# A change to a kernel

A Trainium2 kernel in raw Bass. Each change is traced through the code before it is run; then its result is given, and at the end why.

## The inputs

From the reference program:

~~~python
D_MODEL = 1024
BATCH = 1
SEQ = 512
DEPTH = 2
MIX_W = 768
XATT_HEADS = 4
XATT_DH = 64
XATT_W = XATT_HEADS * XATT_DH
MEM_LEN = 256
CONV_K = 3
ML_HEADS = 6
ML_DH = MIX_W // ML_HEADS
CHUNK = 128
D_IN_CONV = 3 * MIX_W + XATT_W
D_IN_MLSTM = 4 * MIX_W + 2 * ML_HEADS + XATT_W
N_CONV = (DEPTH + 1) // 2
N_MLSTM = DEPTH // 2
N_EXPERTS = 32
N_GROUPS = 8
EXPERTS_PER_GROUP = N_EXPERTS // N_GROUPS
TOP_K = 2
D_FF = 512
MOE_BLOCK = 128
ALPHA = (2.0 * DEPTH) ** 0.25
BETA = (8.0 * DEPTH) ** -0.25
LN_EPS = 1e-5
kernel_name = "hybrid_conv_mlstm_xattn_moe_deepnorm"
_drawn_inputs = setup_inputs
def setup_inputs(seed: int = 0) -> dict:
    key = jax.random.key(seed)
    ks = jax.random.split(key, 20)
    f32 = jnp.float32
    nrm = lambda k, s, sc: jax.random.normal(k, s, f32) * sc
    gate_i = nrm(ks[5], (N_MLSTM, ML_HEADS), 0.1)
    gate_f = jax.random.uniform(ks[6], (N_MLSTM, ML_HEADS), f32, 3.0, 6.0)
    return {
        "x": nrm(ks[0], (BATCH, SEQ, D_MODEL), 1.0),
        "mem": nrm(ks[1], (BATCH, MEM_LEN, D_MODEL), 1.0),
        "conv_w_in": nrm(ks[2], (N_CONV, D_MODEL, D_IN_CONV), D_MODEL ** -0.5),
        "conv_w": nrm(ks[3], (N_CONV, CONV_K, MIX_W), CONV_K ** -0.5),
        "mlstm_w_in": nrm(ks[4], (N_MLSTM, D_MODEL, D_IN_MLSTM), D_MODEL ** -0.5),
        "mlstm_gate_b": jnp.concatenate([gate_i, gate_f], axis=-1),
        "mlstm_norm_g": 1.0 + nrm(ks[7], (N_MLSTM, MIX_W), 0.02),
        "w_kv_mem": nrm(ks[8], (DEPTH, D_MODEL, 2 * XATT_W), D_MODEL ** -0.5),
        "w_out": nrm(ks[9], (DEPTH, MIX_W + XATT_W, D_MODEL), (MIX_W + XATT_W) ** -0.5 * BETA),
        "ln1_g": 1.0 + nrm(ks[10], (DEPTH, D_MODEL), 0.02),
        "ln1_b": nrm(ks[11], (DEPTH, D_MODEL), 0.02),
        "ln2_g": 1.0 + nrm(ks[12], (DEPTH, D_MODEL), 0.02),
        "ln2_b": nrm(ks[13], (DEPTH, D_MODEL), 0.02),
        "router_w": nrm(ks[14], (D_MODEL, N_EXPERTS), D_MODEL ** -0.5),
        "router_b": nrm(ks[15], (N_EXPERTS,), 0.01),
        "w_gate": nrm(ks[16], (DEPTH, N_EXPERTS, D_MODEL, D_FF), D_MODEL ** -0.5),
        "w_up": nrm(ks[17], (DEPTH, N_EXPERTS, D_MODEL, D_FF), D_MODEL ** -0.5),
        "w_down": nrm(ks[18], (DEPTH, N_EXPERTS, D_FF, D_MODEL), D_FF ** -0.5 * BETA),
    }
def setup_inputs(seed=0):
    import zlib
    import numpy as np
    out = dict(_drawn_inputs(seed))
    spreads = {}
    factors = {'mlstm_norm_g': 3.743}
    for name, (base, spread) in spreads.items():
        noise = np.random.default_rng([zlib.crc32(name.encode()), seed]).standard_normal(out[name].shape)
        drawn = base * np.exp(spread * noise) if base else spread * noise
        out[name] = __import__('jax').numpy.asarray(drawn.astype(out[name].dtype))
    for name, factor in factors.items():
        out[name] = (out[name] * factor).astype(out[name].dtype)
    return out
~~~

## The kernel

This version passes the check below. Parts that the changes do not touch are left out, as marked.

~~~python
import concourse.bass as bass
from concourse import mybir
from contextlib import ExitStack
import itertools
F32 = mybir.dt.float32
F32R = mybir.dt.float32r
BF16 = mybir.dt.bfloat16
I32 = mybir.dt.int32
U32 = mybir.dt.uint32
ALU = mybir.AluOpType
ACT = mybir.ActivationFunctionType
AX = mybir.AxisListType
P = 128
D_MODEL = 1024
SEQ = 512
DEPTH = 2
# ... lines 17 to 25 left out
N_EXPERTS = 32
N_GROUPS = 8
PER_GROUP = N_EXPERTS // N_GROUPS
D_FF = 512
ALPHA = (2.0 * DEPTH) ** 0.25
LN_EPS = 1e-5
TT = SEQ // P
KT = D_MODEL // P
MT = MEM_LEN // P
BLK = 64
RING = 3
W_UNIT = 4096
W_EXP = 3 * W_UNIT
UNITS = 3 * RING + 1
STREAM = [("gu", 0, 0), ("gu", 0, 1)]
for _e in range(1, N_EXPERTS):
    STREAM += [("gu", _e, 0), ("gu", _e, 1), ("dn", _e - 1, 0)]
STREAM += [("dn", N_EXPERTS - 1, 0)]
SLOTS = 128
BIG = 1e30
SMALLS = 352
# ... lines 47 to 53 stand in the diff
    def bind(self, eng):
        self.eng = eng
    def then(self, ins):
        ins.then_inc(self.sem, 1)
        self.n += 1
        self.eng.wait_ge(self.sem, self.n)
def build_trunk(nc, x, xT_in, memT_in, conv_slabs, conv_qm, mlstm_w_in, smalls, w_kv_mem, w_out,
                ln1_g, ln1_b, ln2_g, ln2_b, w_pack, out):
    ctx = ExitStack()
    with ctx:
        phase_sems = []
        def sb(name, shape, dt=F32, at=ctx):
            return at.enter_context(nc.sbuf_tensor(name, shape, dt))
        def sem(name, at=ctx):
# ... lines 68 to 78 left out
        x_sb = sb("x_sb", [P, TT, D_MODEL])
# ... lines 80 to 83 left out
        before = sb("before", [P, P], BF16)
        ones_bf = sb("ones_bf", [P, P], BF16)
# ... lines 86 to 88 left out
        zero_bf = sb("zero_bf", [P, 1], BF16)
# ... lines 90 to 95 left out
        stats, mv = sb("stats", [P, TT, 2, 6]), sb("mv", [P, TT, 4])
# ... lines 97 to 113 left out
        bank = [ctx.enter_context(nc.psum_tensor(f"bank{i}", [P, 512], F32)) for i in range(8)]
# ... lines 115 to 130 left out
        in_mem2 = sem("in_mem2")
        in_kv_half = [in_kv[1], sem("in_kv1_values")]
        in_unit = [None] * DEPTH
# ... lines 134 to 136 left out
        def unit(i):
            if i == 3 * RING:
                return xT[:, :, :].rearrange("p k s -> p (k s)")
            return ring[:, i * W_UNIT:(i + 1) * W_UNIT]
# ... lines 141 to 143 left out
            return unit(i).rearrange("p (f c d) -> p f c d", f=2, c=2)
        def load_unit(eng, l, n):
# ... lines 146 to 159 stand in the diff
        class Attention:
            def __init__(self, tag, at, qmT, kT, v, probs, probsT, vec):
                self.qmT, self.kT, self.v, self.probs, self.probsT = qmT, kT, v, probs, probsT
                self.top, self.total, self.inv = vec
                self.scored, self.maxed, self.exped, self.normed, self.turned, self.copied, self.valued, self.out = (
                    sem(f"att_{n}_{tag}", at) for n in ("scored", "maxed", "exped", "normed", "turned", "copied",
# ... lines 166 to 169 left out
            def pe(self, pe, step, p):
# ... lines 171 to 179 left out
                elif step == "T":
                    pe.wait_ge(self.normed, 2 * p + 2)
# ... lines 182 to 197 left out
            def dve(self, dve, step, p):
                if step == "S":
# ... lines 200 to 210 left out
                    for j in range(2):
                        dve.wait_ge(self.exped, 2 * p + j + 1)
                        dve_chain.then(nc.vector.reciprocal(self.inv[:, 4 * j:4 * j + 4], self.total[:, 4 * j:4 * j + 4]))
                        nc.vector.tensor_tensor(self.probs[:, 4 * j:4 * j + 4, :], self.probs[:, 4 * j:4 * j + 4, :],
                                                self.inv[:, 4 * j:4 * j + 4].unsqueeze(2).broadcast_to([P, TT, MEM_LEN]),
                                                ALU.mult).then_inc(self.normed, 1)
# ... lines 217 to 249 left out
        def conv_blocks(ph, pad, onehot, ln_rows):
# ... lines 251 to 284 left out
            pieces = [st for st in units if st[0] in ("cg", "xin", "bg", "qm")]
# ... lines 286 to 588 left out
        def out_blocks(l, ph, mem_l, pad, ln_rows, conv, xgT0, ln2_rows, xturned, xcopied, stored, indexed):
            s = lambda n: sem(f"p1_{n}_{l}", ph)
# ... lines 591 to 599 left out
            slot1, idx_f, most = own("slot1", TT, N_GROUPS), own("idx_f", N_GROUPS), own("most", 3)
            turned_x = [pad[:, 1024 * i:1024 * (i + 1)].rearrange("p (k s) -> p k s", k=KT) for i in range(2)]
            first_rows = pad[:, 2048:2560].rearrange("p (t j r) -> p t j r", t=TT, j=2)
# ... lines 603 to 605 left out
            in_ln, a_done, b_done, half_summed, summed = s("in_ln"), s("a"), s("b"), s("half_summed"), s("summed")
            turned, copied, routed, scaled_logit, scored = s("turned"), s("copied"), s("routed"), s("logit"), s("scored")
# ... lines 608 to 614 stand in the diff
            second_bank = lambda t: bank[3] if t == TT - 1 else bank[4 + t % 2]
            logits_of = lambda t: bank[t % 2][:, 0:N_EXPERTS]
            strips_of = lambda t: bank[t % 2][:, P:2 * P]
            pos_of = lambda t: bank[t % 2][:, POS_AT:POS_AT + PICKED]
            totals = CODE_BANK[:, POS_AT:POS_AT + PICKED]
            def out_sp(sp):
                if conv:
                    conv["taps_done"](sp)
                for row, dst in ((ln1_g, ln_g), (ln1_b, ln_b)):
                    sp.dma_start(dst[:, :], row[l].unsqueeze(0).broadcast_to([P, D_MODEL])).then_inc(in_ln, 16)
# ... lines 625 to 632 left out
                for t in range(TT - 1):
# ... lines 634 to 636 left out
                    sp.wait_ge(normed, t + 1)
                    sp.dma_start(x1_dram[l].rearrange("(t p h) d -> p t (h d)", t=TT, h=2)[:, t, :],
                                 x_sb[:, t, :]).then_inc(stored, 16)
                sp.wait_ge(b_done, TT)
# ... lines 641 to 646 stand in the diff
                    (w_hi, w_lo), (h_hi, h_lo) = ((a[:, k, :] for a in w_half[n]), (a[:, k, t * P:(t + 1) * P] for a in h_half))
                    for i, (a, b) in enumerate(((h_hi, w_hi), (h_lo, w_hi), (h_hi, w_lo))):
# ... lines 649 to 652 left out
                def rests(t):
                    if t == 2:
                        pe.wait_ge(summed, 1)
                    else:
                        pe.wait_ge(half_summed, t + 1)
# ... lines 658 to 662 left out
                def mains(t, ks, parts):
# ... lines 664 to 667 left out
                    if ks[-1] == KT - 1:
                        last.then_inc(b_done if w_half[1][0] in parts else rests_read, 1)
                def second(t, ks):
# ... lines 671 to 674 left out
                    if ks[-1] == KT - 1:
                        last.then_inc(b_done, 1)
                def turn(t, b):
                    if b == 0:
                        pe.wait_ge(half_summed, t + 1)
                    else:
                        pe.wait_ge(summed, t + 1)
# ... lines 682 to 689 left out
                def may_route(t, b):
                    pe.wait_ge(copied, 2 * t + b + 1)
                    if b == 0 and t < 2:
                        pe.wait_ge(half_summed, t + 1)
                    elif b == 0:
                        pe.wait_ge(first_marked, 2 * t - 2)
# ... lines 696 to 712 left out
                def count(t):
                    pe.wait_ge(chosen, t + 1)
                    for q in range(t + 1):
# ... lines 716 to 737 stand in the diff
                    for _ in range(6):
                        nc.tensor.matmul(bank[7][:, :], ones_bf[:, :], zero_bf[:, :].broadcast_to([P, 512]), start=True, stop=True)
# ... lines 740 to 778 left out
                route_strips(2)
                mains(3, range(3, 5), (w_hi,))
# ... lines 781 to 800 stand in the diff
                    for g in range(N_GROUPS):
                        at = (g * TT + t) * CODES
                        last = nc.tensor.matmul(CODE_BANK[:, at:at + CODES], onehot[:, t, g, :], slot_code[:, t, :],
                                                start=True, stop=True)
                for q in range(TT):
                    last = nc.tensor.matmul(totals, ones_bf[:, :], taken[:, q, :], start=(q == 0), stop=(q == TT - 1))
                last.then_inc(coded, 1)
            def out_act(act):
                def turned_in(t, b):
# ... lines 810 to 812 left out
                    nc.scalar.copy(turned_x[t % 2][:, 4 * b:4 * b + 4, :],
                                   T_BANK[b][:, :].rearrange("p (k s) -> p k s", k=4)).then_inc(copied, 1)
                def sqrt_next():
                    nc.scalar.activation(spare[:, :], eps_col[:, :], ACT.Sqrt)
                def strips_in(t):
                    act.wait_ge(routed, 2 * t + 1)
                    nc.scalar.copy(strips[:, :], strips_of(t)).then_inc(strips_out, 1)
# ... lines 820 to 825 left out
                for k in range(KT if conv else 6):
# ... lines 827 to 830 left out
                    nc.scalar.copy(h_half[0][:, k, :], headsT[:, k, :]).then_inc(hi_ready, 1)
                act.wait_ge(in_w_out[l], 16)
                for k in range(KT):
                    nc.scalar.copy(w_half[1][0][:, k, :], w_raw[1][:, k, :]).then_inc(hi_ready, 1)
                sqrt_next()
                turned_in(0, 0)
                for t in range(TT):
# ... lines 838 to 841 left out
                    if t < TT - 1:
                        strips_in(t)
# ... lines 844 to 858 stand in the diff
                def residual(o, t, n, done):
                    half = x_sb[:, t, n * 512:(n + 1) * 512]
                    V.scalar_tensor_tensor(half, half, ALPHA, o[:, :], ALU.mult, ALU.add).then_inc(done, 1)
                def finish_sum(t):
                    xt, m = x_sb[:, t, :], mv[:, t, :]
                    dve.wait_ge(b_done, t + 1)
                    residual(second_bank(t), t, 1, summed)
                    dve.wait_ge(summed, t + 1)
                    then(V.bn_stats(stats[:, t, 1, :], xt[:, 512:1024]))
                    V.bn_aggr(m[:, 0:2], stats[:, t, :, :]).then_inc(var_ready, 1)
# ... lines 869 to 874 left out
                def scale(t, z=slice(0, D_MODEL)):
                    V.scalar_tensor_tensor(x_sb[:, t, z], x_sb[:, t, z], mv[:, t, 2:3], ln_b[:, z], ALU.mult, ALU.add
                                           ).then_inc(normed, 1)
                def scale_logits(t):
# ... lines 879 to 882 left out
                    V.scalar_tensor_tensor(logit[:, :], logits_of(t), mv[:, t, 2:3],
                                           shares[:, 1, :], ALU.mult, ALU.add).then_inc(scaled_logit, 1)
# ... lines 885 to 903 left out
                def place(t):
# ... lines 905 to 908 left out
                    V.tensor_tensor(first_rows[:, t, :, :], pos1[:, t, 0:2].unsqueeze(2).broadcast_to([P, 2, BLK]),
                                    row1_of_block[:, :].unsqueeze(1).broadcast_to([P, 2, BLK]), ALU.is_equal).then_inc(first_marked, 1)
                    V.scalar_tensor_tensor(slot1[:, t, :], pos[:, N_EXPERTS:PICKED], 1.0, taken[:, t, N_EXPERTS:PICKED], ALU.add, ALU.mult
                                           ).then_inc(first_marked, 1)
# ... lines 913 to 926 left out
                V.tensor_reduce(part_shares[:, :, :], gw[:, :, :, :].rearrange("p m k e -> p m e k"), AX.X, ALU.add).then_inc(gw_ready, 1)
# ... lines 928 to 934 left out
                V.scalar_tensor_tensor(gw[:, 0, :, :], shares[:, 0, :].unsqueeze(1).broadcast_to([P, KT, N_EXPERTS]), -1.0 / D_MODEL,
                                       gw[:, 0, :, :], ALU.mult, ALU.add).then_inc(gw_ready, 1)
                for t in range(TT):
                    dve.wait_ge(half_summed, t + 1)
# ... lines 939 to 967 left out
                dve.wait_ge(first_marked, 2 * TT)
                for t in range(TT):
                    V.tensor_reduce(slot_code[:, t, 2:CODES], pos1[:, t, :].rearrange("p (g j) -> p j g", j=PER_GROUP), AX.X, ALU.max)
                    V.tensor_tensor(onehot[:, t, :, :], slot1[:, t, :].unsqueeze(2).broadcast_to([P, N_GROUPS, SLOTS]),
                                    row1_of_slot[:, :].unsqueeze(1).broadcast_to([P, N_GROUPS, SLOTS]),
                                    ALU.is_equal).then_inc(marked, 1)
                dve.wait_ge(coded, 1)
                codes = CODE_BANK[:, 0:N_GROUPS * TT * CODES].rearrange("p (g t c) -> p g t c", t=TT, c=CODES)
                then(V.tensor_reduce(idx_f[:, :], codes[:, :, :, 0:2], AX.XY, ALU.add))
                V.tensor_scalar(tok_of_slot[:, :], idx_f[:, :], -1.0, float(SEQ), ALU.mult, ALU.add).then_inc(indexed, 1)
                then(V.tensor_reduce(slot_pos[:, :, :], codes[:, :, :, 2:CODES].rearrange("p g t c -> p g c t"), AX.X, ALU.add))
                V.tensor_reduce(most[:, 0:1], totals[:, 0:N_EXPERTS], AX.X, ALU.max)
# ... lines 980 to 986 stand in the diff
            w = R0[:, 0:KT * slabs[0][1]].rearrange("p (k n) -> p k n", k=KT)
# ... lines 988 to 996 left out
        def expert_phase(l, mem_l):
            ph = ExitStack()
            ph.callback(end_phase)
            last_layer = l == DEPTH - 1
            with ph:
                s = lambda n: sem(f"{n}_{l}", ph)
# ... lines 1003 to 1020 left out
                picked, xturned, xcopied, gu_done, activated, hid_done = (
                    s("p2_" + n) for n in ("picked", "xturned", "xcopied", "gu_done", "activated", "hid_done"))
                hturned, hcopied, y_done, y_copied = (s("p2_" + n) for n in ("hturned", "hcopied", "y_done", "y_copied"))
                gates_split, gates_coded, gates_read, gated_ready, gturned, gcopied = (
                    s("p2_" + n) for n in ("gates_split", "gates_coded", "gates_read", "gated", "gturned", "gcopied"))
# ... lines 1026 to 1032 stand in the diff
                turned, copied, w1_hi = s("p3_turned"), s("p3_copied"), s("p3_w1_hi")
                kv_done, kv_copied = s("p3_kv_done"), s("p3_kv_copied")
                x2_split = s("p3_x2_split")
                X_BANK, H_BANK, GU_BANK, Y_BANK, ACC = bank[0], bank[1], bank[2:4], bank[4:6], bank[6:8]
                onehot, parts = mem_l["onehot"], mem_l["gate_parts"]
                x1_rows = x1_dram[l].rearrange("(s h) d -> s (h d)", h=2)
                to_rows = out[0] if last_layer else x2_dram
                LAST = N_EXPERTS - 1
                wkv = R2[:, 4096:8192].rearrange("p (h k n) -> p h k n", h=2, k=KT)
                memT = spent.rearrange("p (k m) -> p k m", k=KT)
                by_tile = lambda a, t, b: a[:, 4 * b:4 * b + 4, t * P:(t + 1) * P]
                turn_bank = lambda t, b: bank[(0, 6, 2, 4)[t] + b]
# ... lines 1045 to 1051 stand in the diff
                    def _(sp):
                        def unit_free(n):
                            kind, e, h = STREAM[n]
                            if kind == "gu":
                                sp.wait_ge(gu_done, 2 * e + h + 1)
                            else:
                                sp.wait_ge(y_done, e + 1)
                        def vacated(place):
                            unit_free(max(n for n in range(len(STREAM)) if PLACE[n % UNITS] == place))
                        if l == 0:
                            conv_sp(sp)
# ... lines 1063 to 1074 stand in the diff
                            at, _ = place_of("dn", e)
                            unit_free(len(STREAM) - 2 + i - UNITS)
                            for f, done in ((0, in_unit[l][at]), (1, last_dn[i])):
                                sp.dma_start(down_view(at)[:, f], w_pack[l, e, 2].rearrange("p (f c d) -> p f c d", f=2, c=2)[:, f]
                                             ).then_inc(done, 16)
                        if not last_layer:
# ... lines 1081 to 1084 left out
                            sp.dma_start(memT, memT_in.rearrange("p (k m) -> p k m", k=KT)).then_inc(in_mem2, 16)
# ... lines 1086 to 1090 left out
                        for i in range(3):
                            sp.wait_ge(scattered[i], 16 * len(range(i, N_GROUPS, 3)))
                        if not last_layer:
                            for t in range(TT):
                                sp.dma_start(x_sb[:, t, :], x2_dram[t * P:(t + 1) * P, :]).then_inc(back[t], 16)
# ... lines 1096 to 1098 left out
                    def _(pool):
# ... lines 1100 to 1110 left out
                        pool.wait_ge(xturned, 2)
                        for g in range(3):
                            gather(g)
                        pool.wait_ge(in_ln, 32)
                        for rows in (ln_g, ln_b):
# ... lines 1116 to 1121 stand in the diff
                                                         ).then_inc(scattered[g % 3], 16)
                            if g + 3 < N_GROUPS:
# ... lines 1124 to 1126 left out
                    def _(pe):
                        def turn_rows(k):
# ... lines 1129 to 1133 left out
                            pe.wait_ge(xcopied, k)
# ... lines 1135 to 1139 left out
                            last.then_inc(xturned, 1)
                        def gate_up(e, halves=(0, 1)):
                            if e >= 2:
                                pe.wait_ge(hid_done, e - 1)
                            for h in halves:
                                pe.wait_ge(xcopied, 2 * (e // 2) + h + 1)
                                unit_landed(pe, l, "gu", e, h)
                                gu = gate_up_view(place_of("gu", e, h)[0])
                                for c in range(4):
                                    for f in range(2):
# ... lines 1150 to 1161 stand in the diff
                            if e:
                                pe.wait_ge(hcopied, e)
# ... lines 1164 to 1177 left out
                        def down(e, halves=(0, 1)):
                            if halves == (1,):
                                pe.wait_ge(last_dn[e - LAST + 1], 16)
                            else:
                                unit_landed(pe, l, "dn", e)
                                pe.wait_ge(hcopied, e + 1)
                                if e >= 2:
                                    pe.wait_ge(y_copied, e - 1)
                            dn = down_view(place_of("dn", e)[0])
                            for f in halves:
                                for c in range(2):
                                    for n in range(2):
                                        last = nc.tensor.matmul(Y_BANK[e % 2][64 * n:64 * n + 64, :], hidT[e % 2][:, c, 64 * f:64 * f + 64],
                                                                dn[:, f, c, 512 * n:512 * n + 512],
                                                                start=(f == 0 and c == 0), stop=(f == 1 and c == 1))
                            if 1 in halves:
# ... lines 1194 to 1200 stand in the diff
                            elif j == 0:
                                pe.wait_ge(acc_read, g)
                            for n in range(2):
# ... lines 1204 to 1209 stand in the diff
                            for g in groups:
                                for t in range(TT):
                                    at = (g * TT + t) * 3 * PER_GROUP
                                    last = nc.tensor.matmul(ACC[0][:, at:at + 3 * PER_GROUP], onehot[:, t, g, :],
                                                            parts[:, t, :, :].rearrange("p q j -> p (q j)"), start=True, stop=True)
                            if N_GROUPS - 1 in groups:
                                last.then_inc(gates_coded, 1)
# ... lines 1217 to 1254 left out
                        if not last_layer:
                            def turn_back(t):
                                pe.wait_ge(back[t], 16)
                                if t == 0:
                                    pe.wait_ge(acc_read, N_GROUPS)
# ... lines 1260 to 1267 left out
                            pe.wait_ge(in_mem2, 16)
# ... lines 1269 to 1282 left out
                            for _ in range(40):
                                nc.tensor.matmul(turn_bank(0, 0)[:, 0:P], ones_bf[:, :], ones_bf[:, :], start=True, stop=True)
                    @block.scalar
                    def _(act):
# ... lines 1287 to 1290 left out
                            nc.scalar.activation(hid[e % 2][:, :], GU_BANK[e % 2][:, 0:256], ACT.Silu).then_inc(activated, 1)
                        def put_out(e):
# ... lines 1293 to 1299 stand in the diff
                                                 bias=eps_col[:, :]).then_inc(std_ready, 1)
                        if l == 0:
                            conv_act(act)
                            act.wait_ge(const_ready, 2)
                        out_act(act)
# ... lines 1305 to 1313 left out
                        if not last_layer:
                            for i in range(4):
                                act.wait_ge(kv_done, i + 1)
                                nc.scalar.copy((kmT if i < 2 else vm)[:, i % 2, :], bank[2 + i][:, 0:256]).then_inc(kv_copied, 1)
# ... lines 1318 to 1323 left out
                            for t in range(TT):
                                for b in range(2):
                                    act.wait_ge(turned, 2 * t + b + 1)
                                    nc.scalar.copy(by_tile(x2_half[0], t, b), in_bank(t, b)).then_inc(copied, 1)
                    @block.vector
                    def _(dve):
# ... lines 1330 to 1332 left out
                        def mark_rows(g):
                            if g == 0:
                                dve.wait_ge(stored, 16 * TT)
                                dve.wait_ge(xturned, 2)
                            if g >= 2:
                                dve.wait_ge(xturned, 4 * (g - 1))
# ... lines 1339 to 1349 left out
                        def copy_gates(q):
                            dve.wait_ge(gturned, q + 1)
                            dve.wait_ge(hturned, 2 * q + 2)
                            if q >= 2:
                                dve.wait_ge(combined, 2 * q - 2)
                            V.tensor_copy(gateT[q % 2], H_BANK[:, 2 * P:4 * P].rearrange("p (j r) -> p j r", j=2)).then_inc(gcopied, 1)
                        def rows_in(k):
                            q, h = k // 2, k % 2
                            dve.wait_ge(xturned, k + 1)
# ... lines 1359 to 1361 left out
                            V.tensor_copy(xgT[q % 2][:, 4 * h:4 * h + 4, :], o[:, :].rearrange("p (c r) -> p c r", c=4)).then_inc(xcopied, 1)
# ... lines 1363 to 1365 left out
                        def hidden_in(e):
                            dve.wait_ge(hturned, e + 1)
                            if e >= 2:
                                dve.wait_ge(y_done, e - 1)
# ... lines 1370 to 1382 stand in the diff
                            if g == 0:
                                dve.wait_ge(ln_spread, 2)
# ... lines 1385 to 1387 left out
                            V.scalar_tensor_tensor(x, x, m[:, 2:3], ln_b, ALU.mult, ALU.add).then_inc(normed, 1)
# ... lines 1389 to 1396 left out
                        dve.wait_ge(gates_coded, 1)
                        V.tensor_reduce(slot_gate[:, :, :], ACC[0][:, 0:N_GROUPS * TT * 3 * PER_GROUP].rearrange(
                            "p (g t j) -> p g j t", t=3 * TT, j=PER_GROUP), AX.X, ALU.add).then_inc(gates_read, 1)
# ... lines 1400 to 1407 left out
                        for e in range(2, N_EXPERTS):
# ... lines 1409 to 1416 left out
                            if j == 0 and g + 1 < N_GROUPS:
                                mark_rows(g + 1)
# ... lines 1419 to 1424 stand in the diff
                            for j in range(3):
                                V.memset(by_k(w1_half[0][0])[:, :, 32 * j + ML_HEADS:32 * j + 32].bitcast(F32), 0.0)
                            for i in range(W1_EARLY):
                                dve.wait_ge(w1_hi, i + 1)
                                for g, (part, of) in enumerate(first_slab_weights(i)):
# ... lines 1430 to 1438 left out
        def later_blocks(l, ph, x1_rows, to_rows, ln_g, ln_b, scattered, acc_read):
            s = lambda n: sem(f"later_{n}_{l}", ph)
# ... lines 1441 to 1452 left out
            gated_ready, xturned, xcopied, gu_done, activated, hid_done = (
                s(n) for n in ("gated", "xturned", "xcopied", "gu_done", "activated", "hid_done"))
            hturned, hcopied, y_done, y_copied, gturned, gcopied = (
                s(n) for n in ("hturned", "hcopied", "y_done", "y_copied", "gturned", "gcopied"))
            combined, added, in_gu1, in_dn1, gated_half, code_summed = (
                s(n) for n in ("combined", "added", "in_gu", "in_dn", "gated_half", "code_summed"))
            again, scaled, var_ready, std_ready, normed, put = (
# ... lines 1460 to 1479 left out
            def later_sp(sp):
                def before():
                    for i in range(3):
                        sp.wait_ge(scattered[i], 16 * len(range(i, N_GROUPS, 3)))
                    for t in range(TT):
                        sp.dma_start(x_sb[:, t, :], x1_rows[t * P:(t + 1) * P, :]).then_inc(again, 16)
                def step(e, n, b):
                    sp.wait_ge(y_done, n + 1)
                    for h, done in ((0, in_gu1), (1, in_gu1), (2, in_dn1)):
                        sp.dma_start(unit(3 + h), w_pack[l, bass.ds(e, 1), h].rearrange("o p x -> p (o x)")).then_inc(done, 16)
                def after():
                    for t in range(TT):
                        sp.wait_ge(normed, t + 1)
                        sp.dma_start(to_rows[t * P:(t + 1) * P, :], x_sb[:, t, :]).then_inc(put, 16)
                    sp.wait_ge(put, 16 * TT)
                turns(sp, step, before=before, after=after)
            def later_pool(pool):
                def step(e, n, b):
                    pool.wait_ge(xturned, n + 1)
                    pool.wait_ge(code_read, n + 1)
                    nc.gpsimd.tensor_tensor(rows_idx, idx, no_rows, ALU.add).then_inc(indexed, 1)
# ... lines 1501 to 1628 left out
        def mlstm_phase():
# ... lines 1630 to 1632 left out
            with ph:
# ... lines 1634 to 1681 left out
                pieces = [st for st in script if st[0] not in ("S", "T", "V", "cols")]
# ... lines 1683 to 1732 left out
                with nc.Block() as block:
                    @block.gpsimd
                    def _(pool):
# ... lines 1736 to 1743 left out
                    def _(sp):
# ... lines 1745 to 1759 left out
                    def _(pe):
# ... lines 1761 to 1822 left out
                    def _(act):
                        act_chain.bind(act)
                        then = act_chain.then
                        def take_out(m):
                            what, n, b, _ = results[m]
# ... lines 1828 to 1884 left out
                    def _(dve):
# ... lines 1886 to 1961 left out
        def cell_phase(ph, locals_of):
# ... lines 1963 to 1983 left out
            with nc.Block() as block:
                @block.sync
                def _(sp):
# ... lines 1987 to 1990 left out
                def _(pool):
# ... lines 1992 to 1995 left out
                def _(pe):
# ... lines 1997 to 2097 left out
                def _(act):
# ... lines 2099 to 2131 left out
                def _(dve):
# ... lines 2133 to 2288 left out
        at = 320 + DEPTH * KT * i
# ... lines 2290 to 2309 left out
~~~

## The check

Each version is built for the chip and then run in the instruction-level simulator with its race detector on. The run must end, and the outputs must be finite and agree with the reference within bounds. A version can fail by a data race, a semaphore race, a deadlock, NaN or inf, wrong values, a read of memory that it has not written, or a refusal by the build. The simulator fills memory that was never written with NaN and refuses most reads of bytes that still belong to an earlier tile.

## Change 1, to the kernel above

~~~diff
--- before.py
+++ after.py
@@ -47,7 +47,8 @@
 GATE_ROWS = 96 + ML_HEADS
 PLACE = (0, 1, 2, 5, 4, 6, 8, 7, 3, 9)
 EARLY = (0, 0)
-HALVED = 2
+FIRST_PIECES = (tuple((a, a + 1024) for a in range(0, 4096, 1024)), ((0, 1024), (1024, 2048), (2048, 4096)),
+                ((0, 2048), (2048, 4096)))
 class Chain:
     def __init__(self, sem):
         self.sem, self.n = sem, 0
@@ -146,14 +147,14 @@
             kind, e, h = STREAM[n]
             at = PLACE[n % UNITS]
             eng.dma_start(unit(at), w_pack[l, e, 2 if kind == "dn" else h]).then_inc(in_unit[l][at], 16)
-        def load_half(eng, l, n, a):
+        def load_piece(eng, l, n, a):
             kind, e, h = STREAM[n]
-            at, z = PLACE[n % UNITS], slice(W_UNIT // 2 * a, W_UNIT // 2 * (a + 1))
+            at, z = PLACE[n % UNITS], slice(*FIRST_PIECES[n - UNITS][a])
             eng.dma_start(unit(at)[:, z], w_pack[l, e, 2 if kind == "dn" else h][:, z]).then_inc(in_unit[l][at], 16)
         def unit_landed(eng, l, kind, e, h=0):
             i, use = place_of(kind, e, h)
-            by_halves = use and i in PLACE[:HALVED]
-            eng.wait_ge(in_unit[l][i], 16 * (use + (2 if by_halves else 1)))
+            pieces = len(FIRST_PIECES[PLACE.index(i)]) if use and i in PLACE[:len(FIRST_PIECES)] else 1
+            eng.wait_ge(in_unit[l][i], 16 * (use + pieces))
         def halves_at(name, shape, hi_at, lo_at):
             return [nc.alloc_sbuf_tensor_at(f"{name}_{part}", shape, F32R, offset=at)
                     for part, at in (("hi", hi_at), ("lo", lo_at))]
@@ -608,7 +609,7 @@
             var_ready, std_ready, inv_ready, normed = s("var"), s("std"), s("inv"), s("normed")
             strips_out = s("strips_out")
             chosen, counted, first_marked, marked, coded = s("chosen"), s("counted"), s("first"), s("marked"), s("coded")
-            CODE_BANK, FIRST_BANK, T_BANK, GW_BANK = bank[1], bank[2:4], bank[6:8], bank[6]
+            CODE_BANK, FIRST_BANK, T_BANK, GW_BANK = bank[1], (bank[5], bank[4]), bank[6:8], bank[6]
             CODES, PICKED, POS_AT = 2 + PER_GROUP, N_EXPERTS + N_GROUPS, 256
             w_raw, w_half = w_out_raw, w_out_half
             h_half = heads_half[l]
@@ -641,6 +642,18 @@
                 for n in (8, 9):
                     load_unit(sp, l, n)
                 sp.wait_ge(normed, TT + 1)
+            def pick_first(pe, t, h):
+                pe.wait_ge(first_marked, 2 * t + 1)
+                pe.wait_ge(normed, t + 2 if t == TT - 1 and h else t + 1)
+                if t == 0:
+                    pe.wait_ge(summed, 2 + h)
+                for c in range(4):
+                    at = 512 * h + c * P
+                    last = nc.tensor.matmul(FIRST_BANK[h][:, c * P:(c + 1) * P], x_sb[:, t, at:at + P],
+                                            first_rows[:, t, :, :].rearrange("p j r -> p (j r)"),
+                                            start=(t == 0 and c == 0), stop=(t == TT - 1 and c == 3))
+                if t == TT - 1:
+                    last.then_inc(xturned, 1)
             def out_pe(pe):
                 first_ks = range(KT if conv else 6)
                 def project(o, n, t, k, first=False):
@@ -716,22 +729,6 @@
                         last = nc.tensor.matmul(pos_of(t), before[:, :] if q == t else ones_bf[:, :],
                                                 taken[:, q, :], start=(q == 0), stop=(q == t))
                     last.then_inc(counted, 1)
-                def clear_first(h):
-                    if h:
-                        pe.wait_ge(summed, TT)
-                    else:
-                        pe.wait_ge(half_summed, 3)
-                    nc.tensor.matmul(FIRST_BANK[h][:, :], ones_bf[:, :], zero_bf[:, :].broadcast_to([P, 512]), start=True, stop=False)
-                def pick_first(t, h):
-                    pe.wait_ge(first_marked, 2 * t + 1)
-                    pe.wait_ge(normed, t + 2 if t == TT - 1 and h else t + 1)
-                    for c in range(4):
-                        at = 512 * h + c * P
-                        last = nc.tensor.matmul(FIRST_BANK[h][:, c * P:(c + 1) * P], x_sb[:, t, at:at + P],
-                                                first_rows[:, t, :, :].rearrange("p j r -> p (j r)"),
-                                                start=False, stop=(t == TT - 1 and c == 3))
-                    if t == TT - 1:
-                        last.then_inc(xturned, 1)
                 if conv:
                     conv["all_read"](pe)
                 else:
@@ -781,20 +778,17 @@
                 route_sum(2)
                 route(3, 0)
                 mains(3, range(5, KT), (w_hi,))
-                clear_first(0)
-                pick_first(0, 0)
+                pick_first(pe, 0, 0)
                 turn(TT - 1, 1)
-                pick_first(1, 0)
+                pick_first(pe, 1, 0)
                 route(TT - 1, 1)
                 count(TT - 2)
-                clear_first(1)
-                pick_first(0, 1)
-                pick_first(1, 1)
-                pick_first(2, 0)
+                pick_first(pe, 0, 1)
+                pick_first(pe, 1, 1)
+                pick_first(pe, 2, 0)
                 count(TT - 1)
-                pick_first(2, 1)
-                for h in range(2):
-                    pick_first(TT - 1, h)
+                pick_first(pe, 2, 1)
+                pick_first(pe, TT - 1, 0)
             def code_rows(pe):
                 for t in range(TT):
                     pe.wait_ge(marked, t + 1)
@@ -844,15 +838,18 @@
                     squash(t)
                     if t < TT - 1:
                         sqrt_next()
-                for h in range(2):
-                    act.wait_ge(xturned, h + 1)
-                    if h == 0:
-                        act.wait_ge(b_done, TT)
-                    nc.scalar.copy(xgT0[:, 4 * h:4 * h + 4, :],
-                                   FIRST_BANK[h][:, :].rearrange("p (c r) -> p c r", c=4)).then_inc(xcopied, 1)
+                act.wait_ge(xturned, 1)
+                act.wait_ge(b_done, TT)
+                for j in range(2):
+                    z = slice(BLK * j, BLK * (j + 1))
+                    last = nc.scalar.copy(xgT0[:, 0:4, z], FIRST_BANK[0][:, :].rearrange("p (c r) -> p c r", c=4)[:, :, z])
+                    if j == 0:
+                        last.then_inc(xcopied, 1)
                 act.wait_ge(normed, TT + 1)
                 act.dma_start(x1_dram[l].rearrange("(t p h) d -> p t (h d)", t=TT, h=2)[:, TT - 1, :],
                               x_sb[:, TT - 1, :]).then_inc(stored, 16)
+                act.wait_ge(xturned, 2)
+                nc.scalar.copy(xgT0[:, 4:8, :], FIRST_BANK[1][:, :].rearrange("p (c r) -> p c r", c=4)).then_inc(xcopied, 1)
             def out_dve(dve):
                 then = dve_chain.then
                 V = nc.vector
@@ -980,7 +977,7 @@
                 then(V.tensor_reduce(most[:, 1:2], totals[:, N_EXPERTS:PICKED], AX.X, ALU.max))
                 then(V.scalar_tensor_tensor(most[:, 2:3], most[:, 1:2], float(BLK - SLOTS), most[:, 0:1], ALU.add, ALU.max))
                 then(V.tensor_copy(most_rows[0:1, 0:1], most[0:1, 2:3]))
-            return out_sp, out_pe, code_rows, out_act, out_dve
+            return out_sp, out_pe, pick_first, code_rows, out_act, out_dve
         slabs = [(4 * MIX_W, 2 * ML_HEADS + XATT_W)] + [(512 * i, 512) for i in range(6)]
         by_k = lambda a: a[:, :].rearrange("p (k n) -> p k n", k=KT)
         def first_slab_weights(i):
@@ -1026,7 +1023,7 @@
                 combined, acc_read, var_ready, std_ready, normed, in_ln = (
                     s("p2_" + n) for n in ("combined", "acc_read", "var", "std", "normed", "in_ln"))
                 last_dn = [s(f"p2_last_dn{i}") for i in range(2)]
-                half_read = s("p2_half_read")
+                part_read = s("p2_part_read")
                 in_unit[l] = [s(f"in_unit_{i}") for i in range(UNITS)]
                 back = [s(f"p3_back{t}") for t in range(TT)]
                 ln_spread = s("p2_ln_spread")
@@ -1045,7 +1042,7 @@
                 in_bank = lambda t, b: turn_bank(t, b)[:, :].rearrange("p (k s) -> p k s", k=4)
                 later_sp, later_pool, later_pe, later_act, later_dve = later_blocks(
                     l, ph, x1_rows, to_rows, ln_g, ln_b, scattered, acc_read)
-                out_sp, out_pe, code_rows, out_act, out_dve = out_blocks(
+                out_sp, out_pe, pick_first, code_rows, out_act, out_dve = out_blocks(
                     l, ph, mem_l, pad, ln_rows, conv, xgT[0], (ln_g, ln_b), xturned, xcopied, stored, indexed)
                 with nc.Block() as block:
                     @block.sync
@@ -1063,12 +1060,15 @@
                         out_sp(sp)
                         for row, dst in ((ln2_g, ln_g), (ln2_b, ln_b)):
                             sp.dma_start(dst[0:1, :], row[l].unsqueeze(0)).then_inc(in_ln, 16)
-                        for n in range(UNITS, UNITS + HALVED):
-                            sp.wait_ge(half_read, n - UNITS + 1)
-                            load_half(sp, l, n, 0)
-                            unit_free(n - UNITS)
-                            load_half(sp, l, n, 1)
-                        for n in range(UNITS + HALVED, len(STREAM) - 2):
+                        read = 0
+                        for i, pieces in enumerate(FIRST_PIECES):
+                            for a in range(len(pieces) - 1):
+                                read += 1
+                                sp.wait_ge(part_read, read)
+                                load_piece(sp, l, UNITS + i, a)
+                            unit_free(i)
+                            load_piece(sp, l, UNITS + i, len(pieces) - 1)
+                        for n in range(UNITS + len(FIRST_PIECES), len(STREAM) - 2):
                             unit_free(n - UNITS)
                             load_unit(sp, l, n)
                         for i, e in enumerate((LAST - 1, LAST)):
@@ -1116,6 +1116,9 @@
                             nc.gpsimd.partition_broadcast(rows[:, :], rows[0:1, :]).then_inc(ln_spread, 1)
                         for g in range(N_GROUPS):
                             pool.wait_ge(normed, g + 1)
+                            if g == N_GROUPS - 3:
+                                for done in last_dn if last_layer else (in_mem2,):
+                                    pool.wait_ge(done, 16)
                             nc.gpsimd.indirect_dma_start(to_rows,
                                                          bass.IndirectOffsetOnAxis(ap=tok_of_slot[:, g:g + 1], axis=0),
                                                          xg[g % 3], None, bounds_check=SEQ - 1, oob_is_err=False
@@ -1150,12 +1153,14 @@
                                         last = nc.tensor.matmul(GU_BANK[e % 2][64 * f:64 * f + 64, :],
                                                                 xgT[e // 2 % 2][:, 4 * h + c, 64 * (e % 2):64 * (e % 2) + 64],
                                                                 gu[:, c, f, :], start=(h == 0 and c == 0), stop=(h == 1 and c == 3))
-                                    if c == 1 and 2 * e + h < HALVED:
-                                        last.then_inc(half_read, 1)
+                                    if 2 * e + h < len(FIRST_PIECES) and 1024 * c + 1024 in [end for _, end in FIRST_PIECES[2 * e + h][:-1]]:
+                                        last.then_inc(part_read, 1)
+                                    if e == 0 and h == 0 and c == 2:
+                                        pick_first(pe, TT - 1, 1)
                                     if e == 1 and h == 1 and c % 2:
                                         code_gates(range(2 * c - 2, 2 * c + 2))
                                 last.then_inc(gu_done, 1)
-                                if e == 0 and h == 0:
+                                if e == 0 and h == 1:
                                     code_rows(pe)
                         def turn_hidden(e):
                             pe.wait_ge(hid_done, e + 1)
@@ -1194,7 +1199,7 @@
                                 last.then_inc(y_done, 1)
                         def combine(e):
                             g, j = e // PER_GROUP, e % PER_GROUP
-                            pe.wait_ge(y_copied, e + 1)
+                            pe.wait_ge(y_copied, e + (2 if e == LAST else 1))
                             pe.wait_ge(gcopied, e // 2 + 1)
                             if e == 0:
                                 pe.wait_ge(gates_read, 1)
@@ -1204,6 +1209,8 @@
                                 rows = slice(64 * n, 64 * n + 64)
                                 last = nc.tensor.matmul(ACC[n][:, :], gateT[e // 2 % 2][rows, e % 2, :], y[e % 2][rows, :],
                                                         start=(j == 0), stop=(j == PER_GROUP - 1))
+                                if e == LAST and n == 0:
+                                    last.then_inc(gates_coded, 1)
                             last.then_inc(combined, 1)
                         def code_gates(groups):
                             pe.wait_ge(gates_split, 1)
@@ -1293,7 +1300,8 @@
                             act.wait_ge(y_done, e + 1)
                             if e >= 2:
                                 act.wait_ge(combined, e - 1)
-                            nc.scalar.copy(y[e % 2][:, :], Y_BANK[e % 2][:, :]).then_inc(y_copied, 1)
+                            z = slice(0, 256 if e == LAST else 512)
+                            nc.scalar.copy(y[e % 2][:, z], Y_BANK[e % 2][:, z]).then_inc(y_copied, 1)
                         def std(g):
                             act.wait_ge(var_ready, g + 1)
                             nc.scalar.activation(mv[:, g % TT, 3:4], mv[:, g % TT, 1:2], ACT.Sqrt,
@@ -1370,13 +1378,21 @@
                             V.tensor_copy(hidT[e % 2][:, :, :].rearrange("p c r -> p (c r)"), H_BANK[:, 0:256]).then_inc(hcopied, 1)
                         def finish(g):
                             x, m = xg[g % 3], mv[:, g % TT, :]
-                            dve.wait_ge(combined, PER_GROUP * (g + 1))
-                            for n in range(2):
+                            def add(n):
                                 half = x[:, 512 * n:512 * n + 512]
-                                last = V.scalar_tensor_tensor(half, half, ALPHA, ACC[n][:, :], ALU.mult, ALU.add)
-                            last.then_inc(acc_read, 1)
+                                return V.scalar_tensor_tensor(half, half, ALPHA, ACC[n][:, :], ALU.mult, ALU.add)
+                            if g == N_GROUPS - 1:
+                                dve.wait_ge(gates_coded, 2)
+                                then(add(0))
+                                V.bn_stats(stats[:, g % TT, 0, :], x[:, 0:512])
+                                dve.wait_ge(combined, PER_GROUP * (g + 1))
+                            else:
+                                dve.wait_ge(combined, PER_GROUP * (g + 1))
+                                add(0)
+                            add(1).then_inc(acc_read, 1)
                             dve.wait_ge(acc_read, g + 1)
-                            V.bn_stats(stats[:, g % TT, 0, :], x[:, 0:512])
+                            if g < N_GROUPS - 1:
+                                V.bn_stats(stats[:, g % TT, 0, :], x[:, 0:512])
                             then(V.bn_stats(stats[:, g % TT, 1, :], x[:, 512:1024]))
                             V.bn_aggr(m[:, 0:2], stats[:, g % TT, :, :]).then_inc(var_ready, 1)
                             dve.wait_ge(var_ready, g + 1)
@@ -1419,6 +1435,9 @@
                             hidden_in(e)
                             if e % 2:
                                 copy_gates(e // 2)
+                        dve.wait_ge(y_done, N_EXPERTS)
+                        dve.wait_ge(combined, LAST - 1)
+                        V.tensor_copy(y[LAST % 2][:, 256:512], Y_BANK[LAST % 2][:, 256:512]).then_inc(y_copied, 1)
                         finish(N_GROUPS - 1)
                         later_dve(dve)
                         if not last_layer:
~~~

### Trace

1. The hunks in order.
 - Constants: `HALVED` becomes `FIRST_PIECES`, with 4, 3 and 2 pieces.
 - `load_piece` and `unit_landed`: `in_unit` counts for places 0, 1, 2.
 - `FIRST_BANK` moves from banks 2, 3 to 5, 4.
 - `pick_first` is hoisted, `clear_first` removed, and `start=(t == 0 and c == 0)` takes its place.
 - `out_act`: `xgT0` rows 0:4 are copied in two parts, with `xcopied` on the first. The h=1 copy comes after the x1 store.
 - The sp loop: `part_read` replaces `half_read`.
 - Pool: an added wait at g = 5 on `last_dn` or `in_mem2`.
 - `gate_up`: `part_read` increments, `pick_first(pe, TT - 1, 1)` inside, `code_rows` one half later.
 - `combine`: `y_copied` 33 at LAST, and a `gates_coded` increment.
 - `put_out(LAST)` copies columns 0:256, and VectorE copies 256:512.
 - `finish(7)` is split on `gates_coded` 2.

2. Pieces. `gu[:, c, f, :]` is 512 wide, so chunk c spans 1024 columns. For n=0 the inner ends are 1024, 2048, 3072, so c = 0, 1, 2 increment. For n=1, c = 0, 1. For n=2 (`STREAM[2]` = gu 1 0, with 2*e+h = 2), c = 1. The total is six. The sp loop waits for 1, 2, 3, then `gu_done` 1; 4, 5, then `gu_done` 2; 6, then `gu_done` 3. Each piece overwrites columns already streamed. At c = 3 there is no part increment, so `gu_done` is alone on its matmul.

3. Landing counts. Place 0: use 0 gives 16, and four pieces add 64, making 80 = 16*(1+4). Use 2 gives 96 = 16*(2+4). Place 1: 16*(1+3) = 64. Place 2: 16*(1+2) = 48. Only full totals are waited for, so partial DMA counts cannot mislead the wait. The half loads of the last `dn` units still add 16 to `in_unit`, which keeps the same form.

4. Do banks 5 and 4 still hold something at `pick_first(pe, 0, h)`? `second_bank` gives bank 4 at t=0, bank 5 at t=1, bank 4 at t=2 and bank 3 at t=3. h=0 waits `summed` 2, so the bank 5 reader for t=1 is done. h=1 waits `summed` 3, so the bank 4 reader for t=2 is done. The old `clear_first(1)` at the same spot waited for `summed` TT, so 3 is reachable. `summed` 2 needs `b_done` 2; the exact PE order of `second(1)` is left out.

5. Accumulation without the clearing matmul. The first matmul (t=0, c=0) writes 128 output partitions with start. The Trainium skill's PSUM page says such a start clears the written-bits of the whole bank on the written quadrants. So c = 1, 2, 3 find clear bits and overwrite, and t = 1..3 add. Of the printed lines, none writes bank 5 or 4 in between: turns use 6 and 7, routing and counts 0 and 1.

6. `gate_up(0, 0)`. It waits `xcopied` 1, from ACT after `xturned` 1 (`pick_first(pe, 3, 0)`). It writes bank 2. At c = 2 the inserted pick writes bank 4, so GU's open group is untouched. It waits `first_marked` 7 and `normed` 5, which the old code also awaited before `code_rows`. Then `xturned` reaches 2, ACT copies, `xcopied` reaches 2 and h=1 proceeds. `code_rows` then gives `coded`. None of the printed waits before `normed` 5 needs `coded`. No cycle.

7. The unsignalled second part of the `xgT0` copy (columns 64:128). Its reader is `gate_up(1, 0)`, whose own wait is only `xcopied` 1. But PE has already passed `xcopied` 2 in `gate_up(0, 1)`, an increment on a later ACT copy in a strict FIFO queue. Closed. Expert 0 reads columns 0:64 only. `down(0)` on bank 4 and `down(1)` on bank 5 also follow that wait.

8. GU banks 2 and 3. They were last read by the half sums and by `finish_sum(3)`; `turn(3, 1)` waits `summed` 4 on PE beforehand. H_BANK is bank 1, read by `out_dve` after `coded`. `turn_hidden(0)` waits `hid_done`, whose line is not printed.

9. Pool's new wait at g = 5. Gathers end with `gather(7)`, issued after scatter 4, so PE needs nothing from pool after that. `last_dn` needs `unit_free(84)` and `unit_free(85)`, that is `gu_done` 58 and `y_done` 28. `in_mem2` is loaded before the printed `scattered` waits; its preceding lines 1081 to 1084 are left out. No cycle is visible.

10. `gates_coded`: 1 from `code_gates(range(4, 8))`, 2 from `combine(31)` at n=0. VectorE waits 1 long before 2. In `finish(7)`, `add(0)` reads bank 6 while PE writes bank 7, and `then(add(0))` orders the following `bn_stats`. Fine.

11. `y_copied` now has two writers. Could the VectorE increment stand in for `put_out(30)`? `down(31)` needs only `y_copied` 30. VectorE waits `y_done` 32 and `combined` 30, neither of which names `put_out(30)`. If `combine(30)`, waiting for 31, is issued after `down(31)`, the VectorE increment could satisfy it. The PE order sits in left-out lines 1217 to 1254, so this stays possible only. The wait for 33 itself needs every increment.

12. The two copies of the last result. ACT: `act.wait_ge(y_done, e + 1)` = 32, `combined` 30, then it reads `Y_BANK[1][:, 0:256]`. VectorE: `dve.wait_ge(y_done, N_EXPERTS)` = 32, `dve.wait_ge(combined, LAST - 1)` = 30, then it reads `Y_BANK[1][:, 256:512]`. Both read bank 5, on all 128 partitions. Is anything between them? Neither waits on the other's `y_copied` increment; both are released by the same two values. The SBUF writes are disjoint and the old `y[1]` reader, `combine(29)`, is done.

13. Do disjoint columns help? The Trainium skill's PSUM page says two different engines may not access one bank and quadrant together, reads against reads included, even at disjoint columns. It measured ScalarE read against VectorE read as a collision with wrong data. Here both become ready at the completion of the same matmul, so overlap is the expected schedule. The earlier ACT/VectorE split of GU runs through `activated`; this one has no such semaphore.

14. Weighing. Pieces, banks, start flags and the moved pick close. Two places remain: the unordered pair of reads on bank 5 at the last expert of each layer, present on every schedule, and the possible substitution on `y_copied` in step 11. The bank conflict ranks first, as its lines are all printed. The forecast is a failure by PSUM bank conflict. The main doubt is whether the race detector counts two reads as a conflict; if it does not, a pass is likely.

Verdict before the run: it fails with a data race (chance of passing: 42 in 100).

### Result

The version failed with a data race.

~~~text
PsumBankConflict: PSUM bank conflict (core 0): DVE READ(bank5) and the earlier Activation READ(bank5) both use PSUM bank 5, partitions 0-31, and nothing orders them: the earlier instruction is Activation instruction #190 and engine DVE is only synchronized with Activation instructions through #188.
Prior Instruction I-4051 : ACT TensorCopy wait:S[p2_combined_0]>=30 out=[dt.float32@pad_0_set+512:[[2560, 128], [1, 256]]] in=[dt.float32@bank5_set:[[512, 128], [1, 256]]]  update:S[p2_y_copied_0]++1
Current Instruction I-5119 : DVE TensorCopy wait:S[p2_combined_0]>=30 out=[dt.float32@pad_0_set+768:[[2560, 128], [1, 256]]] in=[dt.float32@bank5_set+256:[[512, 128], [1, 256]]]  update:S[p2_y_copied_0]++1
~~~

## Trying a fix

Steps 12 and 13 found it: Activation #190 (I-4051, `put_out(31)`) and DVE I-5119 read bank 5, DVE knowing Activation only through #188. DVE needs ACT's 32nd `y_copied` increment first; that wait orders both reads and closes step 11's substitution, while another column split would still collide.

~~~diff
--- before.py
+++ after.py
@@ -1437,4 +1437,5 @@
                                 copy_gates(e // 2)
                         dve.wait_ge(y_done, N_EXPERTS)
+                        dve.wait_ge(y_copied, N_EXPERTS)
                         dve.wait_ge(combined, LAST - 1)
                         V.tensor_copy(y[LAST % 2][:, 256:512], Y_BANK[LAST % 2][:, 256:512]).then_inc(y_copied, 1)
~~~

ACT supplies exactly 32 increments, and VectorE adds the 33rd only after waiting for them, so it cannot stand in for an earlier one. `put_out(31)` needs `y_done` 32 and `combined` 30, neither of which needs this VectorE copy, so no cycle arises. `combine(LAST)` still waits for 33. The main risk is a fault hidden behind the first one, in the later blocks, the left-out loads before `in_mem2`, or layer 1; a pass remains more likely. Chance of passing: 80 in 100.

The patched version passed the check.

The run confirms that the check accepts the ordered reads, in both layers; the patched version was not run on a chip. The patch cures the fault and keeps both copies, but gives up the overlap of the two copies of expert 31's result, which now run one after the other. No separate run tests the closing of step 11's substitution; it follows from the wait for ACT's 32 increments. No further place to mend shows in the printed lines.

## Why change 1 failed

The deciding rule comes from the Trainium skill's PSUM page: two engines must be ordered on one bank and quadrant, reads included. Before the change, in the printed lines, `put_out` on ACT was the only reader of an expert's result in `Y_BANK[e % 2]`, so no second reader had to be ordered against it.

On a chip the results could be wrong where the two reads overlap in time. That page measured such a pair of reads as a collision error, colliding readers mostly getting wrong data.

The trace in hindsight. Steps 12 and 13 decided it, and both hold. In step 9, the clause that PE "needs nothing from pool after that" is too wide: except in the last layer, `turn_back` waits for `back`, which sp loads only after its `scattered` waits. It holds for the expert loop, and the step's finding of no cycle stands.

The result settles step 14's doubt: the check does object to two reads. Step 11's possible substitution on `y_copied` was not reported. In the patched version the VectorE increment is ordered after all 32 of ACT's, and so after those that any earlier wait counts. The pieces, the `FIRST_BANK` move and the `gates_coded` use of steps 2 to 10 remain in the patched version.

Steps 4, 8, 9 and 11 left points to unprinted lines and said so. Step 13's remark that the GU split "runs through `activated`" rests partly on VectorE lines that are not printed.

To carry over. When the evacuation of one PSUM bank is split by columns between ScalarE and VectorE on the same partitions, check that one engine's copy is ordered after the other's, for instance by a wait on the increment attached to the other's copy. A shared producer semaphore orders neither copy after the other, and accesses to disjoint columns of one bank and quadrant can still collide, even reads; different banks or different quadrants do not.
